# A change to a kernel

A Trainium2 kernel in raw Bass. Each change is traced through the code before it is run; then its result is given, and at the end why.

## The inputs

From the reference program:

~~~python
D_MODEL = 1024
BATCH = 1
SEQ = 256
DEPTH = 2
GRID_W = 64
CTX_LEN = 256
EPS = 1e-6
CONV_DIM = 512
CONV_K = 31
MLSTM_HEADS = 4
MLSTM_DIM = 1024
MLSTM_HEAD_DIM = MLSTM_DIM // MLSTM_HEADS
MLSTM_CHUNK = 64
M_INIT = -1e30
ATTN_HEADS = 8
ATTN_KV_HEADS = 2
ATTN_GROUP = ATTN_HEADS // ATTN_KV_HEADS
ATTN_HEAD_DIM = 64
ATTN_DIM = ATTN_HEADS * ATTN_HEAD_DIM
KV_DIM = ATTN_KV_HEADS * ATTN_HEAD_DIM
Q_BLOCK = 128
ROPE_THETA = 10000.0
D_FF = 2816
FFN_CONV_K = 3
N_BRANCH = 3
IN_SIZES = (2 * CONV_DIM, 3 * MLSTM_DIM, MLSTM_DIM, 4 * MLSTM_HEADS, ATTN_DIM, KV_DIM, KV_DIM, N_BRANCH * D_MODEL)
N_IN = sum(IN_SIZES)
HEAD_DIM = 64
ROT_DIM = HEAD_DIM // 4
ROPE_THETA_2 = 500000.0
DIFF_HEADS = 4
DIFF_VDIM = 2 * HEAD_DIM
SB_HEADS = 8
MOBA_HEADS = 8
MOBA_BLOCK = 256
MOBA_TOPK = 3
MOBA_Q_CHUNK = 64
FFN_DIM = 2816
NORM_EPS = 1e-6
DIFF_QK_W = DIFF_HEADS * 2 * HEAD_DIM
DIFF_W = DIFF_HEADS * DIFF_VDIM
SB_W = SB_HEADS * HEAD_DIM
MOBA_W = MOBA_HEADS * HEAD_DIM
def setup_inputs(seed=0):
    out = dict(first_inputs(seed))
    for name, value in second_inputs(seed + 1).items():
        if name != "x":
            out[name + "_2"] = value
    return out
def setup_inputs(seed=0):
    import zlib
    import numpy as np
    out = dict(_drawn_inputs(seed))
    spreads = {}
    factors = {'norm1_w': 4.37,
     'norm2_w': 4.007,
     'branch_gate_b': 8.0,
     'conv_dw_b': 3.169,
     'conv_ln_w': 6.954,
     'conv_ln_b': 5.573,
     'mlstm_norm_w': 8.0,
     'q_norm_w': 8.0,
     'k_norm_w': 8.0,
     'ffn_conv_b': 3.202,
     'diff_norm_g_2': 16.924,
     'g_ffn1_pre_2': 11.202,
     'g_ffn1_post_2': 22.498,
     'g_mix_post_2': 12.475,
     'g_ffn2_pre_2': 15.287,
     'g_ffn2_post_2': 30.911,
     'lam_q1_2': 2.833,
     'g_mix_pre_2': 3.004}
    for name, (base, spread) in spreads.items():
        noise = np.random.default_rng([zlib.crc32(name.encode()), seed]).standard_normal(out[name].shape)
        drawn = base * np.exp(spread * noise) if base else spread * noise
        out[name] = jnp.asarray(drawn.astype(out[name].dtype))
    for name, factor in factors.items():
        out[name] = (out[name] * factor).astype(out[name].dtype)
    return out
~~~

## The kernel

This version passes the check below. Parts that the changes do not touch are left out, as marked.

~~~python
from contextlib import ExitStack
import numpy as np
import concourse.bass as bass
from concourse import mybir
F32 = mybir.dt.float32
ACT = mybir.ActivationFunctionType
ALU = mybir.AluOpType
AX = mybir.AxisListType
P = 128
D = 1024
KD = D // P
SEQ = 256
CTX = 256
NT = CTX + SEQ
X0 = CTX
# ... lines 16 to 22 left out
HD = 256
QT = NT // P
AH = 8
DH = 64
FF = 2816
FK = FF // P
# ... lines 29 to 32 left out
GRID_W = 64
# ... lines 34 to 36 left out
EARLY, LATE = [0, 1, 2, 3], [4, 5, 6, 7, 8, 9, 10, 11]
MEAN_AT, VARIANCE_AT = 1, 4
DIFF_NORM_AT = [10, 12]
# ... lines 40 to 50 stand in the diff
O_AQ = O_G + 4 * HEADS
O_AK = O_AQ + AH * DH
O_AV = O_AK + 2 * DH
# ... lines 54 to 63 left out
def offsets(table):
    at, out = 0, {}
# ... lines 66 to 75 left out
def constants():
# ... lines 77 to 95 left out
    row, col = np.floor(t / GRID_W).astype(np.float32), (t % GRID_W).astype(np.float32)
# ... lines 97 to 117 left out
    put("pick", (i[:, None] % 32 == np.arange(2)[None, :]).astype(np.float32))
    return c
class Unit:
# ... lines 121 to 128 stand in the diff
        self.bank_at = self.slot_at = 0
        self.units, self.blocks, self.weights = {}, {}, []
        self.per_bank, self.per_slot = [0] * BANKS, [0] * RING
    def take_units(self, name, n):
        out = []
        for _ in range(n):
            b = self.bank_at % BANKS
            out.append(Unit(b, self.bank_uses[b], self.per_bank))
            self.bank_uses[b] += 1
            self.bank_at += 1
        self.units.setdefault(name, []).extend(out)
        return out
    def take_blocks(self, name, dram, n, cols, first=0):
# ... lines 142 to 148 stand in the diff
        self.weights.append((out, dram, first, cols))
        return out
    def gemm(self, name, dram, n_blocks, cols, n_units, first=0):
# ... lines 152 to 157 stand in the diff
        for b in range(n_blocks):
            self.gemm(name, dram, 1, cols, per_block, b)
            if b < len(chunks):
# ... lines 161 to 164 left out
def make_plan():
    plan = Plan()
# ... lines 167 to 225 left out
        for b, cols in enumerate((1536, 1536, 2048)):
# ... lines 227 to 238 left out
    plan.before2 = (list(plan.bank_uses), list(plan.slot_uses))
    plan.bank_at += -plan.bank_at % BANKS
    plan.slot_at += -plan.slot_at % RING
    plan.per_bank, plan.per_slot = [0] * BANKS, [0] * RING
    n_weights = len(plan.weights)
# ... lines 244 to 250 stand in the diff
        plan.take_units("lam", 1)
        plan.take_units("mpre", 1)
        plan.gemm("qk2", "qk2", 12, SLOT, 24)
# ... lines 254 to 274 left out
        plan.per_bank[b] = plan.bank_uses[b] - plan.before2[0][b]
    for s in range(RING):
        plan.per_slot[s] = plan.slot_uses[s] - plan.before2[1][s]
    plan.weights1, plan.weights2 = plan.weights[:n_weights], plan.weights[n_weights:]
# ... lines 279 to 302 left out
def piece_columns(ps):
    at, out = 0, []
# ... lines 305 to 308 left out
class Tally:
    def __init__(self, per):
        self.made, self.taken, self.per, self.layer = {}, {}, per, None
    def scaled(self, sem, n):
        return n if self.layer is None else n + self.layer * self.per[sem.name]
    def sent(self, sem):
        self.made[sem.name] = self.made.get(sem.name, 0) + 1
        return self.made[sem.name]
    def at(self, sem, n):
        return self.scaled(sem, n)
    def next(self, sem, n=1):
        self.taken[sem.name] = self.taken.get(sem.name, 0) + n
        return self.scaled(sem, self.taken[sem.name])
def build(nc, dram, out, plan, weights, per):
    ctx = ExitStack()
    with ctx:
        def sb(name, cols):
            return ctx.enter_context(nc.sbuf_tensor(name, [P, cols], F32))
        def sem(name):
            return ctx.enter_context(nc.semaphore(name))
        def cut(t, at, *dims):
            n = int(np.prod(dims))
            a = t[:, at:at + n]
            if len(dims) == 2:
                a = a.rearrange("p (a b) -> p a b", b=dims[1])
            if len(dims) == 3:
                a = a.rearrange("p (a b c) -> p a b c", b=dims[1], c=dims[2])
            return a
        res_t, h_t, ring_t = sb("residual", KD * NT), sb("normed", KD * NT), sb("weight_ring", RING * SLOT)
        res, hn = cut(res_t, 0, KD, NT), cut(h_t, 0, KD, NT)
# ... lines 339 to 346 stand in the diff
        def little(*dims):
            n = int(np.prod(dims))
            first = next(at)
# ... lines 350 to 354 left out
        s1, s2 = little(KD, 2), little(KD, 2)
        hpost = little(2 * KD)
# ... lines 357 to 364 left out
        ident, ones, bd = cst("ident", P), cst("ones", P), cst("bd", P)
# ... lines 366 to 373 left out
        vaug = cut(region_a, 8192, QT, HEADS, HD + 1)
        merged, oat = cut(region_a, 0, KD, NT), cut(region_a, 4096, 4, NT)
        hid = cut(region_a, 0, FK, NT)
# ... lines 377 to 382 stand in the diff
        upad = cut(region_b, 0, CK, 2, PADW)
        csig = cut(region_b, 2288, 2, NT)
        gbuf = cut(region_b, 3312, 6, NT)
# ... lines 386 to 397 left out
        fsil = cut(region_b, 2048, 2, NT)
# ... lines 399 to 402 left out
        bank = [ctx.enter_context(nc.psum_tensor(f"bank{b}", [P, 512], F32)) for b in range(BANKS)]
        conditions_landed, inputs_landed = sem("conditions_landed"), sem("inputs_landed")
        slot_landed = [sem(f"slot{s}_landed") for s in range(RING)]
        bank_full = [sem(f"bank{b}_full") for b in range(BANKS)]
        bank_free = [sem(f"bank{b}_free") for b in range(BANKS)]
        out_stored = sem("out_stored")
        act_step, dve_step = sem("act_step"), sem("dve_step")
        cc_cleared, silu_c, mod_ready, res_ready, sq_ready, post_sq = (sem(n) for n in (
            "cc_cleared", "silu_c", "mod_ready", "res_ready", "sq_ready", "post_sq"))
        sum_ready, rstd_ready, scaled, h_ready, h2_ready, gate_abs = (sem(n) for n in (
            "sum_ready", "rstd_ready", "scaled", "h_ready", "h2_ready", "gate_abs"))
        gate_ln, gate_am, v_room, warg_ready, w_exp, pw_ready = (sem(n) for n in (
            "gate_ln", "gate_am", "v_room", "warg_ready", "w_exp", "pw_ready"))
        hr_ready, hnorm_ready, asq_ready, ars_ready, ars_used, aqn_ready = (sem(n) for n in (
            "hr_ready", "hnorm_ready", "asq_ready", "ars_ready", "ars_used", "aqn_ready"))
        aqk_ready, amax_ready, aexp_ready, anorm_ready, zarg_ready, apt_ready = (sem(n) for n in (
            "aqk_ready", "amax_ready", "aexp_ready", "anorm_ready", "zarg_ready", "apt_ready"))
        apt_half, conv_done, lnx_ready, lsq_ready, lnr_ready, lnz_ready = (sem(n) for n in (
            "apt_half", "conv_done", "lnx_ready", "lsq_ready", "lnr_ready", "lnz_ready"))
        conv_h, merged_ready, cv_mid, silu_ready, hid_ready, lam_prod = (sem(n) for n in (
# ... lines 423 to 428 stand in the diff
            if i.__class__ is not int or i:
                n = n + i * step
            if per_layer and (l.__class__ is not int or l):
                n = n + l * per_layer
            return n
        def emptied(eng, u, l=0):
            eng.wait_ge(bank_free[u.bank], count(u, 0, l) + 1)
# ... lines 436 to 455 left out
        block = ctx.enter_context(nc.Block())
        @block.sync
        def _(sp):
# ... lines 459 to 472 stand in the diff
                    n = len(blocks)
                    looped = max(0, n // RING - 1)
                    if looped < 2 or any(where(blocks[j]) != where(blocks[j % RING]) for j in range(looped * RING)):
                        looped = 0
                    j = 0
                    while j < n:
                        if j == RING and looped:
                            with sp.Fori(0, looped) as i:
# ... lines 481 to 494 stand in the diff
            order2 = [b for blocks, *_ in plan.weights2 for b in blocks]
            last_in_slot = [[b for b in order1 if b.slot == s][-1] for s in range(RING)]
            last2 = [[b for b in order2 if b.slot == s][-1] for s in range(RING)]
# ... lines 498 to 504 stand in the diff
            def before1(p):
                return order1[p0 + p - RING], 0
            stream(plan.weights1[RING // 2:], before1)
# ... lines 508 to 514 left out
            def later_layer(l):
                def before(p):
# ... lines 517 to 523 left out
            sp.wait_ge(res_ready, DVE_RES)
            sp.dma_start(out, res[:, :, X0:NT]).then_inc(out_stored, 16)
            sp.wait_ge(out_stored, 16)
        @block.tensor
        def _(pe):
            T = Tally(per)
            def begin(u, i=0, l=0, step=1):
                n = count(u, i, l, step)
                if n.__class__ is not int or n > 0:
                    pe.wait_ge(bank_free[u.bank], n)
            def landed(b, i=0, l=0):
                pe.wait_ge(slot_landed[b.slot], (count(b, i, l) + 1) * 16)
            def tile(b, t, n=1):
                return ring_t[:, b.slot * SLOT + t * P:b.slot * SLOT + (t + n) * P]
# ... lines 538 to 544 left out
            def gemm(name, src, c0, c1, l=0, ready=None, after=None):
                units, blocks = plan.units[name], plan.blocks[name]
                n_full = len(blocks) // RING
                def body(i, first, n):
                    for r in range(n):
                        b = blocks[first + r]
                        landed(b, i, l)
                        for m in range(2):
                            u = units[2 * (first + r) + m]
                            begin(u, i, l)
                            product(bank[u.bank][:, 0:c1 - c0], b, m * KD, src, c0, c1,
                                    ready=(lambda k: pe.wait_ge(ready, T.next(ready)))
# ... lines 557 to 574 left out
            def down(name, src, c0, c1, ready, l=0, after=None):
                units, blocks = plan.units[name], plan.blocks[name]
                for m, u in enumerate(units):
                    begin(u, 0, l)
                    for half in range(2):
                        b = blocks[2 * m + half]
                        landed(b, 0, l)
                        mm = product(bank[u.bank][:, 0:c1 - c0], b, 0, src, c0, c1, 11, 11 * half, half == 0, half == 1,
                                     ready if m == 0 else None)
                    mm.then_inc(bank_full[u.bank], 1)
                    if after:
                        after(m)
            def column_sums(name, lhs, src_tiles, waits, l=0):
                u = plan.units[name][0]
                begin(u, 0, l)
                n = src_tiles[0].shape[-1]
                for k, s in enumerate(src_tiles):
                    for w in waits[k]:
                        pe.wait_ge(w, T.next(w))
                    mm = nc.tensor.matmul(bank[u.bank][:, 0:n], lhs, s, start=k == 0, stop=k == len(src_tiles) - 1)
                mm.then_inc(bank_full[u.bank], 1)
            def norm_sums(name, c0, l=0):
                column_sums(name, ones, [hn[:, k, c0:NT] for k in range(KD)], [[sq_ready]] * KD, l)
            def norm_sum(name, c0, l=0):
                column_sums(name, ones, [hn[:, 0, c0:NT]], [[sum_ready]], l)
# ... lines 600 to 748 left out
            for l in range(DEPTH):
# ... lines 750 to 784 left out
                for h, b in enumerate(plan.blocks[f"v{l}"]):
                    landed(b)
                    cols = tile(b, 0, 2 * KD).rearrange("p (m k c) -> p k m c", m=2, k=KD)
# ... lines 788 to 799 left out
                pe.wait_ge(gate_am, T.next(gate_am))
                for x, u in enumerate(plan.units[f"gateT{l}"]):
# ... lines 802 to 805 left out
                    mm.then_inc(bank_full[u.bank], 1)
                attention1(l, mlstm(l, full))
                merge([f"mg{l}.{b}" for b in range(3)], 0, c0, NT,
                      [(cacc, c0, NT, CK, lambda: pe.wait_ge(conv_h, T.next(conv_h, CK))),
# ... lines 810 to 814 left out
                def next_modulation(m):
                    if full and m < 5:
                        if m:
                            columns(l + 1, EARLY[m - 1])
# ... lines 819 to 829 stand in the diff
                begin(u, 0, l)
                pe.wait_ge(lam_prod, T.next(lam_prod))
                nc.tensor.matmul(bank[u.bank][:, 0:2], ones, lamp, start=True, stop=True).then_inc(bank_full[u.bank], 1)
# ... lines 833 to 835 left out
                for x, b in enumerate(plan.blocks["v2"]):
                    landed(b, 0, l)
                    cols = tile(b, 0, 2 * KD).rearrange("p (m k c) -> p k m c", m=2, k=KD)
                    for t in range(2):
# ... lines 840 to 845 left out
                        mm.then_inc(bank_full[u.bank], 1)
# ... lines 847 to 935 left out
        def _(act):
# ... lines 937 to 939 left out
            def table(name):
                if loaded[0] != name:
                    act.preload_act_table_set(name)
                    loaded[0] = name
            EXP_LN, SIGMOID, SILU = "natural_log_exp_and_others", "sigmoid_and_others", "silu_and_others"
            def full_bank(u, i=0, l=0, step=1):
                act.wait_ge(bank_full[u.bank], count(u, i, l, step) + 1)
            def step(ins):
                ins.then_inc(act_step, 1)
                return A.sent(act_step)
            def own(n):
                act.wait_ge(act_step, A.at(act_step, n))
            def rstd_of(u, n, width, dst, ready, l=0, scale=-0.5):
                table(EXP_LN)
                full_bank(u, 0, l)
                a_(dst, bank[u.bank][:, 0:n], ACT.Ln, bias=eps, scale=1.0 / width).then_inc(bank_free[u.bank], 1)
                act.wait_ge(bank_free[u.bank], count(u, 0, l) + 1)
                a_(dst, dst, ACT.Exp, scale=scale).then_inc(ready, 1)
# ... lines 958 to 1178 left out
            def layer2(l):
                def pre(name):
                    squares(lambda k: res[:, k, X0:NT], X0, lambda k: act.wait_ge(res_ready, A.next(res_ready)), sq_ready)
                    rstd_of(plan.units[name][0], SEQ, D, rstd[:, X0:NT], rstd_ready, l)
                def post(name, raw):
                    table(EXP_LN)
                    for m, u in enumerate(plan.units[raw]):
                        full_bank(u, 0, l)
# ... lines 1187 to 1203 stand in the diff
                pre("mpre")
                for m, u in enumerate(plan.units["qk2"]):
                    full_bank(u, 0, l)
                    a_(qk2[:, m, :], bank[u.bank][:, 0:SEQ], ACT.Copy).then_inc(bank_free[u.bank], 1)
# ... lines 1208 to 1212 left out
                def exps(n):
                    if n < 16:
                        act.wait_ge(amax_ready, A.next(amax_ready))
# ... lines 1216 to 1218 left out
                    else:
                        act.wait_ge(amax_ready, A.next(amax_ready))
# ... lines 1221 to 1223 left out
                def turned_copy(n):
                    if 3 <= n < 8:
                        full_bank(plan.units[f"o2.{(n - 2) // 2}"][0], 0, l)
                    if n >= 10 and n % 2 == 0:
                        act.wait_ge(apt_half, A.next(apt_half))
                    if n >= 9 and n % 2:
                        full_bank(plan.units[f"o2.{(n - 2) // 2}"][0], 0, l)
                    if n < 16:
                        u = plan.units[f"t2.{n}"][0]
                        full_bank(u, 0, l)
                        a_(pt2[:, n % 2, :], bank[u.bank][:, 0:W3], ACT.Copy).then_inc(bank_free[u.bank], 1)
                    else:
                        act.wait_ge(zarg_ready, A.next(zarg_ready))
                        a_(pt2[:, n % 2, :], au2[:, n % 2, :], ACT.Exp).then_inc(apt_ready, 1)
                for n in range(-2, 24):
# ... lines 1239 to 1242 left out
                    if n in DIFF_NORM_AT:
                        x = DIFF_NORM_AT.index(n)
                        if x:
                            act.wait_ge(ars_used, A.next(ars_used))
                        rstd_of(plan.units["dnorm"][x], 2 * SEQ, 2 * DH, rstd[:, :], ars_ready, l)
                A.next(apt_half)
                merge_gates([f"mg2.{b}" for b in range(3)], l, None, SEQ)
# ... lines 1250 to 1256 stand in the diff
            V = Tally(per)
            v = nc.vector
            def full_bank(u, i=0, l=0, step=1):
                dve.wait_ge(bank_full[u.bank], count(u, i, l, step) + 1)
            def step(ins):
                ins.then_inc(dve_step, 1)
                return V.sent(dve_step)
            def own(n):
                dve.wait_ge(dve_step, V.at(dve_step, n))
            def summed(k, c0):
                dve.wait_ge(post_sq, V.next(post_sq))
                if k > 1:
                    own(partial[0])
                if k:
                    ins = v.tensor_tensor(hn[:, 0, c0:NT], hn[:, 0, c0:NT], hn[:, k, c0:NT], ALU.add)
                    if k < KD - 1:
                        partial[0] = step(ins)
                    else:
                        ins.then_inc(sum_ready, 1)
            partial = [0]
            def own_residual():
                dve.wait_ge(res_ready, V.at(res_ready, V.made["res_ready"]))
            def norm1(l, c0, gain):
                dve.wait_ge(rstd_ready, V.next(rstd_ready))
                for k in range(KD):
                    for half, (a, b) in enumerate(((0, CTX), (X0, NT))):
                        if a < c0:
                            continue
                        ins = v.scalar_tensor_tensor(hn[:, k, a:b], res[:, k, a:b], gain[:, k, 1 - half:2 - half],
# ... lines 1286 to 1289 left out
            def add_residual(units, l, c0, gate, sums=True, after=None):
                for m, u in enumerate(units):
# ... lines 1292 to 1295 left out
                    ins = v.scalar_tensor_tensor(res[:, m, X0:NT], bank[u.bank][:, X0 - c0:NT - c0],
# ... lines 1297 to 1544 left out
            for l in range(DEPTH):
# ... lines 1546 to 1580 left out
                def taps(j):
                    for tap in (0, 2):
                        for n in (2 * j, 2 * j + 1):
# ... lines 1584 to 1588 left out
                            dst, src = segs(cv[:, n % 4, 0:w]), segs(bank[u.bank][:, 0:w])
                            a, b = (slice(1, SEQ), slice(0, SEQ - 1)) if tap == 0 else (slice(0, SEQ - 1), slice(1, SEQ))
                            ins = v.scalar_tensor_tensor(dst[:, :, a], src[:, :, b], p1(l, "fcw", 3 * n + tap),
# ... lines 1592 to 1594 left out
                            else:
                                ins.then_inc(bank_free[u.bank], 1)
                def product_of(j):
                    dve.wait_ge(silu_ready, V.next(silu_ready))
                    emptied(dve, plan.units[f"up{l}"][2 * j])
                    v.tensor_tensor(hid[:, j, c0:NT], cv[:, (2 * j) % 4, 0:w], fsil[:, j % 2, 0:w], ALU.mult
                                    ).then_inc(hid_ready, 1)
# ... lines 1602 to 1611 left out
            def layer2(l):
                X = slice(X0, NT)
                def pre(gain):
                    dve.wait_ge(rstd_ready, V.next(rstd_ready))
                    own_residual()
# ... lines 1617 to 1625 stand in the diff
                        v.tensor_tensor(res[:, k, X], res[:, k, X], yb[:, k, :], ALU.add).then_inc(res_ready, 1)
                        V.sent(res_ready)
                    for k in range(KD):
                        last = step(v.scalar_tensor_tensor(yb[:, k, :], yb[:, k, :], gain(k), rstd[:, X],
                                                           ALU.mult, ALU.mult))
                        if k:
# ... lines 1632 to 1651 stand in the diff
                pre("mpre")
                emptied(dve, plan.units["qk2"][-1], l)
                for x, u in enumerate(plan.units["rope2"]):
# ... lines 1655 to 1658 left out
                    v.tensor_tensor(t, bank[u.bank][:, :].rearrange("p (a c) -> p a c", a=2),
                                    cst("sin2", SEQ).unsqueeze(1).to_broadcast(both), ALU.mult).then_inc(bank_free[u.bank], 1)
                    last = step(v.tensor_tensor(q, q, cst("cos2", SEQ).unsqueeze(1).to_broadcast(both), ALU.mult))
                    own(last)
                    v.tensor_tensor(q, q, t, ALU.add).then_inc(rope_ready, 1)
                    V.sent(rope_ready)
                    dve.wait_ge(rope_ready, V.at(rope_ready, V.made["rope_ready"]))
# ... lines 1666 to 1682 left out
                def finish(n):
                    if n < 16:
# ... lines 1685 to 1691 left out
                        if n < 8:
# ... lines 1693 to 1697 left out
                            for q in range(2):
                                ins = v.scalar_tensor_tensor(x[:, q, :], y[:, q, :], r0[:, q:q + 1], x[:, q, :],
# ... lines 1700 to 1726 left out
                for n in range(-2, 24):
                    if n - 1 in DIFF_NORM_AT:
                        x = DIFF_NORM_AT.index(n - 1)
                        y = ob2[:, 2 * x:2 * x + 2, :]
                        dve.wait_ge(ars_ready, V.next(ars_ready))
# ... lines 1732 to 1745 left out
                        y = ob2[:, 2 * x:2 * x + 2, :]
                        v.tensor_tensor(dsq[:, x], y, y, ALU.mult).then_inc(asq_ready, 1)
                store(11)
# ... lines 1749 to 1757 stand in the diff
    a = w.reshape(k // P, P, m // (m_tiles * P), m_tiles, P)
    return np.ascontiguousarray(a.transpose(2, 1, 3, 0, 4)).reshape(m // (m_tiles * P), P, m_tiles * k)
def moving(w):
    k, m = w.shape
    a = w.reshape(2, k // (2 * P), P, m // 512, 512)
    return np.ascontiguousarray(a.transpose(3, 0, 2, 1, 4)).reshape(m // 256, P, 2 * k)
def halves(w):
# ... lines 1765 to 1770 stand in the diff
def beside(gate, proj):
    return np.concatenate([tiles(gate, 1), tiles(proj, 1)], axis=2)
def columns(v):
# ... lines 1774 to 1776 left out
def layouts(inp):
# ... lines 1778 to 1826 left out
    for l in range(DEPTH):
# ... lines 1828 to 1839 left out
        layer = {"qk2": tiles(np.concatenate([dq, dk, mq, mk, sq, sk], axis=1), 2),
                 "v2": tiles(np.concatenate([dv, sv, mv], axis=1), 2),
                 "wo2": tiles(f["w_out_2"][l], 2)}
        for b, key in enumerate(("w_diff_o_2", "w_sb_o_2", "w_moba_o_2")):
# ... lines 1844 to 1856 stand in the diff
    import concourse.bacc as bacc
    from concourse.bass_utils import run_bass_kernel_spmd as run
    nc = bacc.Bacc("TRN2", target_bir_lowering=False, num_devices=1)
    arrays, w = layouts(inputs)
    feeds, dram, weights = {}, {}, {}
    for name, a in arrays.items():
        feeds[f"in_{name}"] = a
        dram[name] = nc.dram_tensor(f"in_{name}", a.shape, F32, kind="ExternalInput").ap()
# ... lines 1865 to 1873 left out
~~~

## The check

Each version is built for the chip and then run in the instruction-level simulator with its race detector on. The run must end, and the outputs must be finite and agree with the reference within bounds. A version can fail by a data race, a semaphore race, a deadlock, NaN or inf, wrong values, a read of memory that it has not written, or a refusal by the build. The simulator fills memory that was never written with NaN and refuses most reads of bytes that still belong to an earlier tile.

## Change 1, to the kernel above

~~~diff
--- before.py
+++ after.py
@@ -40,11 +40,15 @@
 RING = 4
 SLOT = 2048
 BANKS = 8
-PER_LAYER = {"sq_ready": 3 * KD, "post_sq": 3 * KD, "sum_ready": 3, "rstd_ready": 6, "h2_ready": 3 * KD,
+SUM_RING = 3
+HALF_TILES = [4, 4, 3]
+PER_LAYER = {"sums_made": 272, "sums_used": 68, "one_copied": 52, "hid2_ready": 2 * FK, "silu_ready": 2 * FK, "turned_ready": 32,
+             "mix_step": 104, "chunk_done": 16,
+             "sq_ready": 3 * KD, "post_sq": KD + 6, "last_sq": 2, "sum_ready": 3, "rstd_ready": 6, "h2_ready": 3 * KD,
              "res_ready": 3 * KD, "lam_prod": 1,
              "rope_ready": 8, "amax_ready": 24, "aexp_ready": 40, "anorm_ready": 20, "zarg_ready": 8,
              "apt_ready": 8, "apt_half": 8, "asq_ready": 2, "ars_ready": 2, "ars_used": 1, "ob_ready": 1,
-             "merged_ready": KD, "act_step": 8, "dve_step": 127}
+             "merged_ready": KD, "act_step": 8, "dve_step": 117}
 O_CONV, O_Q, O_K, O_V = 0, 2 * CONV, 2 * CONV + D, 2 * CONV + 2 * D
 O_O = O_V + D
 O_G = O_O + D
@@ -121,8 +125,11 @@
     def __init__(self, bank, n, per):
         self.bank, self.n, self.per = bank, n, per
 class Block:
-    def __init__(self, slot, n, per):
-        self.slot, self.n, self.per, self.after = slot, n, per, None
+    def __init__(self, slot, n, per, cols):
+        self.slot, self.n, self.per, self.cols, self.after = slot, n, per, cols, None
+class Chunk:
+    def __init__(self, n):
+        self.n = n
 class Plan:
     def __init__(self):
         self.bank_uses, self.slot_uses = [0] * BANKS, [0] * RING
@@ -142,7 +149,7 @@
         out = []
         for _ in range(n):
             s = self.slot_at % RING
-            out.append(Block(s, self.slot_uses[s], self.per_slot))
+            out.append(Block(s, self.slot_uses[s], self.per_slot, cols))
             self.slot_uses[s] += 1
             self.slot_at += 1
         self.blocks.setdefault(name, []).extend(out)
@@ -152,6 +159,13 @@
         units, blocks = self.take_units(name, n_units), self.take_blocks(name, dram, n_blocks, cols, first)
         for b, block in enumerate(blocks):
             block.after = units[((b + 1) * n_units + n_blocks - 1) // n_blocks - 1]
+    def paired_down(self, name, first_chunk):
+        units = self.take_units(name, KD)
+        blocks = self.take_blocks(name, name, 3 * KD // 2, SLOT)
+        for b, block in enumerate(blocks):
+            p, c = divmod(b, 3)
+            block.cols = 4 * HALF_TILES[c] * P
+            block.after = units[2 * p + 1] if c == 2 else Chunk(first_chunk + 2 * p + c)
     def rows(self, l, c):
         self.gemm(f"rows{l}.{c}", f"ada{l}", 2, SLOT, 1, 2 * c)
     def with_chunks(self, name, dram, n_blocks, cols, per_block, l, chunks):
@@ -244,7 +258,7 @@
     for f in (1, 2):
         plan.take_units(f"f{f}pre", 1)
         plan.gemm(f"f{f}up", f"f{f}up", 22, SLOT, 44)
-        plan.gemm(f"f{f}dn", f"f{f}dn", 16, 11 * P, KD)
+        plan.paired_down(f"f{f}dn", KD * (f - 1))
         plan.take_units(f"f{f}post", 1)
         if f == 2:
             break
@@ -339,8 +353,10 @@
         par, con = sb("parameters", NPAR), sb("constants", NCON)
         region_a, region_b = sb("region_a", 12304), sb("region_b", 7680)
         osig_t, cacc_t = sb("region_o", KD * NT), sb("conv_sum", CK * NT)
-        gA, aT, emT = sb("gate_max", NT), sb("gate_columns", NT), sb("floor_columns", NT)
-        qa_t, va_t = sb("attn_qk", 5 * NT), sb("attn_v", QT * P)
+        mixer_t = sb("mixer_small", 9 * NT)
+        gA, aT, emT = (mixer_t[:, i * NT:(i + 1) * NT] for i in range(3))
+        qa_t, va_t = mixer_t[:, 3 * NT:8 * NT], mixer_t[:, 8 * NT:9 * NT]
+        wsum = cut(mixer_t, 0, SUM_RING, 3, NT)
         rstd = sb("rstd", NT)
         small, silu_t = sb("small", 480), sb("silu_c", KD * 32)
         at = iter(range(0, 480))
@@ -377,6 +393,8 @@
         qk2, vt2 = cut(region_a, 0, 24, SEQ), cut(region_a, 6144, 2, 12 * P)
         ob2 = cut(region_a, 9216, 12, SEQ)
         hid2 = cut(region_a, 0, FK, SEQ)
+        hid2_t = [cut(region_a, FK * SEQ + i * FK // 2 * P, FK // 2, P) for i in range(3)]
+        mix2, one2 = cut(region_b, 3072, 2, 4 * P), cut(region_b, 4096, 2, P)
         osig, cacc = cut(osig_t, 0, KD, NT), cut(cacc_t, 0, CK, NT)
         merged2, yb = cut(osig_t, 0, KD, SEQ), cut(osig_t, 2048, KD, SEQ)
         qa, va = cut(qa_t, 0, 5, NT), cut(va_t, 0, QT, P)
@@ -423,6 +441,9 @@
             "conv_h", "merged_ready", "cv_mid", "silu_ready", "hid_ready", "lam_prod"))
         rope_ready, ob_ready = (sem(n) for n in (
             "rope_ready", "ob_ready"))
+        sums_made, sums_used, one_copied, hid2_ready, turned_ready, mix_step, chunk_done = (sem(n) for n in (
+            "sums_made", "sums_used", "one_copied", "hid2_ready", "turned_ready", "mix_step", "chunk_done"))
+        last_sq = sem("last_sq")
         def count(use, i=0, l=0, step=1):
             per_layer = use.per[use.bank if isinstance(use, Unit) else use.slot]
             n = use.n
@@ -459,14 +480,18 @@
             loads = [(par[:, :], dram["par"]), (cc, dram["cc"]), (con[:, :], dram["con"]),
                      (res[:, :, 0:CTX], dram["ctx"]), (res[:, :, X0:NT], dram["x"])]
             def wait_done(b, i=0, i_step=0, l=0):
-                sp.wait_ge(bank_full[b.after.bank], count(b.after, i, l, i_step) + 1)
-            def load(b, name, j, cols, l=None):
+                if isinstance(b.after, Chunk):
+                    sp.wait_ge(chunk_done, b.after.n + l * per["chunk_done"] + 1)
+                else:
+                    sp.wait_ge(bank_full[b.after.bank], count(b.after, i, l, i_step) + 1)
+            def load(b, name, j, l=None):
                 src = weights[name][j] if l is None else weights[name][l * N_BLOCKS[name] + j]
-                sp.dma_start(ring_t[:, b.slot * SLOT:b.slot * SLOT + cols], src).then_inc(slot_landed[b.slot], 16)
+                sp.dma_start(ring_t[:, b.slot * SLOT:b.slot * SLOT + b.cols], src[:, 0:b.cols]
+                             ).then_inc(slot_landed[b.slot], 16)
             def span(b, turn):
                 return turn.after.n - b.after.n
             def where(b):
-                return b.after.bank
+                return None if isinstance(b.after, Chunk) else b.after.bank
             def stream(segments, previous, l=None):
                 p = 0
                 for blocks, array, first, cols in segments:
@@ -481,14 +506,14 @@
                                 for r in range(RING):
                                     b = blocks[r]
                                     wait_done(b, i, span(b, blocks[r + RING]), 0 if l is None else l)
-                                    load(blocks[r], array, (i + 1) * RING + (first + r), cols, l)
+                                    load(blocks[r], array, (i + 1) * RING + (first + r), l)
                             j += looped * RING
                             p += looped * RING
                             continue
                         before, lb = previous(p)
                         if before is not None:
                             wait_done(before, 0, 0, lb)
-                        load(blocks[j], array, first + j, cols, l)
+                        load(blocks[j], array, first + j, l)
                         j += 1
                         p += 1
             order1 = [b for blocks, *_ in plan.weights1 for b in blocks]
@@ -498,7 +523,7 @@
             for dst, src in loads[:2]:
                 sp.dma_start(dst, src).then_inc(conditions_landed, 16)
             for j in range(RING):
-                load(order1[j], "ada0", j, SLOT)
+                load(order1[j], "ada0", j)
             for dst, src in loads[2:]:
                 sp.dma_start(dst, src).then_inc(inputs_landed, 16)
             p0 = RING
@@ -819,11 +844,82 @@
                         if m < 4:
                             rows(l + 1, EARLY[m])
                 down(f"dn{l}", hid, c0, NT, lambda j: pe.wait_ge(hid_ready, T.next(hid_ready)), after=next_modulation)
+            def run(out_ap, lhs, rhs, n, start, stop):
+                for k in range(n):
+                    mm = nc.tensor.matmul(out_ap, lhs(k), rhs(k), start=start and k == 0, stop=stop and k == n - 1)
+                return mm
+            def seven(x, b, y_bank, x_bank, n, act, begins, ends, l):
+                s = x % SUM_RING
+                def quarter(q):
+                    return lambda k: tile(b, q * n + k)
+                def summed(i):
+                    return lambda k: wsum[:, s, i, k * P:(k + 1) * P]
+                def col(bank_, i):
+                    return bank_[:, i * P:(i + 1) * P]
+                landed(b, 0, l)
+                act.wait("b11")
+                run(col(y_bank, 0), quarter(0), act.b11, n, begins, False)
+                act.wait("b21")
+                run(col(y_bank, 1), quarter(1), act.b21, n, False, False)
+                pe.wait_ge(sums_made, T.next(sums_made, 2))
+                act.wait("t3")
+                run(col(y_bank, 3), quarter(2), act.t3, n, False, False)
+                pe.wait_ge(sums_made, T.next(sums_made))
+                act.wait("t2")
+                y_last = run(col(y_bank, 2), summed(1), act.t2, n, False, ends)
+                pe.wait_ge(sums_made, T.next(sums_made))
+                run(col(x_bank, 1), summed(2), act.b22, n, begins, False)
+                run(col(x_bank, 0), summed(0), act.t1, n, False, False).then_inc(sums_used, 1)
+                act.wait("t4")
+                return y_last, run(col(x_bank, 2), quarter(3), act.t4, n, False, ends)
+            class Halves:
+                def __init__(self, src, t1, t2, t4, k0, n, c0, wait):
+                    self.b11, self.b21 = (lambda k: src[:, k0 + k, c0:c0 + P]), (lambda k: src[:, k0 + n + k, c0:c0 + P])
+                    self.t3 = lambda k: src[:, k0 + k, c0 + P:c0 + 2 * P]
+                    self.b22 = lambda k: src[:, k0 + n + k, c0 + P:c0 + 2 * P]
+                    self.t1, self.t2, self.t4 = t1, t2, t4
+                    self.wait = wait
             def ffn(f, l):
                 norm_sums(f"f{f}pre", X0, l)
-                gemm(f"f{f}up", hn, X0, NT, l, ready=h2_ready)
-                down(f"f{f}dn", hid2, 0, SEQ, lambda j: emptied(pe, plan.units[f"f{f}up"][2 * j + 1], l), l)
-                norm_sum(f"f{f}post", X0, l)
+                base = (f - 1) * (FK + 3 * KD // 2)
+                units, blocks = plan.units[f"f{f}up"], plan.blocks[f"f{f}up"]
+                def up_wait(what):
+                    if what in ("b11", "b21"):
+                        pe.wait_ge(h2_ready, T.next(h2_ready, KD // 2))
+                    else:
+                        pe.wait_ge(turned_ready, T.next(turned_ready, 2 if what == "t3" else 1))
+                for j, b in enumerate(blocks):
+                    y, x = units[2 * j], units[2 * j + 1]
+                    begin(y, 0, l)
+                    begin(x, 0, l)
+                    act = Halves(hn, lambda k: hn[:, k, 0:P], lambda k: hn[:, 4 + k, 0:P], lambda k: hn[:, k, P:2 * P],
+                                 0, KD // 2, X0, up_wait if j == 0 else lambda what: None)
+                    y_last, x_last = seven(base + j, b, bank[y.bank], bank[x.bank], KD // 2, act, True, True, l)
+                    y_last.then_inc(bank_full[y.bank], 1)
+                    x_last.then_inc(bank_full[x.bank], 1)
+                def down_wait(n):
+                    def wait(what):
+                        if what in ("b11", "b21"):
+                            pe.wait_ge(hid2_ready, T.next(hid2_ready, n))
+                        else:
+                            pe.wait_ge(turned_ready, T.next(turned_ready, 2 if what == "t3" else 1))
+                    return wait
+                units, blocks = plan.units[f"f{f}dn"], plan.blocks[f"f{f}dn"]
+                for p in range(KD // 2):
+                    y, x = units[2 * p], units[2 * p + 1]
+                    begin(y, 0, l)
+                    begin(x, 0, l)
+                    for c, n in enumerate(HALF_TILES):
+                        act = Halves(hid2, lambda k, c=c: hid2_t[0][:, 4 * c + k, :], lambda k, c=c: hid2_t[1][:, 4 * c + k, :],
+                                     lambda k, c=c: hid2_t[2][:, 4 * c + k, :], 8 * c, n, 0,
+                                     down_wait(n) if p == 0 else lambda what: None)
+                        y_last, x_last = seven(base + FK + 3 * p + c, blocks[3 * p + c], bank[y.bank], bank[x.bank], n, act,
+                                               c == 0, c == 2, l)
+                        if c < 2:
+                            x_last.then_inc(chunk_done, 1)
+                    y_last.then_inc(bank_full[y.bank], 1)
+                    x_last.then_inc(bank_full[x.bank], 1)
+                column_sums(f"f{f}post", ones, [hn[:, k, X0:NT] for k in (0, 1, 6, 7)], [[sum_ready], [], [last_sq], []], l)
             def layer2(l):
                 ffn(1, l)
                 u = plan.units["lam"][0]
@@ -1187,17 +1283,33 @@
                         a_(hn[:, m, X0:NT], bank[u.bank][:, 0:SEQ], ACT.Square).then_inc(post_sq, 1)
                         a_(yb[:, m, :], bank[u.bank][:, 0:SEQ], ACT.Copy).then_inc(bank_free[u.bank], 1)
                     rstd_of(plan.units[name][0], SEQ, D, rstd[:, X0:NT], rstd_ready, l)
+                def first_product(j, y, before):
+                    full_bank(y, 0, l)
+                    if before is not None:
+                        emptied(act, before, l)
+                    a_(one2[:, j % 2, :], bank[y.bank][:, 0:P], ACT.Copy).then_inc(one_copied, 1)
                 def up(name):
                     table(SILU)
+                    units = plan.units[name]
                     for j in range(FK):
-                        u = plan.units[name][2 * j]
-                        full_bank(u, 0, l)
+                        first_product(j, units[2 * j], units[2 * j - 4] if j >= 2 else None)
+                        emptied(act, units[2 * j + 1], l)
                         if j >= 2:
-                            emptied(act, plan.units[name][2 * j - 3], l)
-                        a_(fsil[:, j % 2, 0:SEQ], bank[u.bank][:, 0:SEQ], ACT.Silu).then_inc(bank_free[u.bank], 1)
+                            act.wait_ge(hid2_ready, A.next(hid2_ready))
+                        a_(fsil[:, j % 2, 0:SEQ], mix2[:, j % 2, 0:SEQ], ACT.Silu).then_inc(silu_ready, 1)
+                    A.next(hid2_ready, 2)
+                def post_pairs(name, raw):
+                    table(EXP_LN)
+                    units = plan.units[raw]
+                    for p in range(KD // 2):
+                        first_product(p, units[2 * p], units[2 * p - 4] if p >= 2 else None)
+                        emptied(act, units[2 * p + 1], l)
+                        a_(hn[:, 2 * p:2 * p + 2, X0:NT], yb[:, 2 * p:2 * p + 2, :], ACT.Square
+                           ).then_inc(post_sq if p < KD // 2 - 1 else last_sq, 1)
+                    rstd_of(plan.units[name][0], SEQ, D, rstd[:, X0:NT], rstd_ready, l)
                 pre("f1pre")
                 up("f1up")
-                post("f1post", "f1dn")
+                post_pairs("f1post", "f1dn")
                 u = plan.units["lam"][0]
                 full_bank(u, 0, l)
                 a_(lame, bank[u.bank][:, 0:2], ACT.Exp).then_inc(bank_free[u.bank], 1)
@@ -1250,7 +1362,7 @@
                 post("mpost", "wo2")
                 pre("f2pre")
                 up("f2up")
-                post("f2post", "f2dn")
+                post_pairs("f2post", "f2dn")
             layers(act, A, layer2)
         @block.vector
         def _(dve):
@@ -1617,9 +1729,82 @@
                     for k in range(KD):
                         v.scalar_tensor_tensor(hn[:, k, X], res[:, k, X], p2(l, gain, k), rstd[:, X], ALU.mult, ALU.mult
                                                ).then_inc(h2_ready, 1)
+                        V.sent(h2_ready)
+                paired = []
+                for f in (1, 2):
+                    paired += [(b, KD // 2) for b in plan.blocks[f"f{f}up"]]
+                    paired += [(b, HALF_TILES[c % 3]) for c, b in enumerate(plan.blocks[f"f{f}dn"])]
+                def sums(x):
+                    b, n = paired[x]
+                    if x >= SUM_RING:
+                        dve.wait_ge(sums_used, V.next(sums_used))
+                    dve.wait_ge(slot_landed[b.slot], (count(b, 0, l) + 1) * 16)
+                    a11, a12, a21, a22 = (ring_t[:, b.slot * SLOT + q * n * P:b.slot * SLOT + (q + 1) * n * P] for q in range(4))
+                    s1, s2, s4 = (wsum[:, x % SUM_RING, i, 0:n * P] for i in range(3))
+                    v.tensor_tensor(s1, a21, a22, ALU.add).then_inc(sums_made, 1)
+                    first = V.sent(sums_made)
+                    v.tensor_tensor(a21, a11, a21, ALU.subtract).then_inc(sums_made, 1)
+                    V.sent(sums_made)
+                    dve.wait_ge(sums_made, V.at(sums_made, first))
+                    v.tensor_tensor(s2, s1, a11, ALU.subtract).then_inc(sums_made, 1)
+                    dve.wait_ge(sums_made, V.at(sums_made, V.sent(sums_made)))
+                    v.tensor_tensor(s4, a12, s2, ALU.subtract).then_inc(sums_made, 1)
+                    V.sent(sums_made)
+                def halves(src, k0, n, c0, t1, t2, t4):
+                    b11, b12 = src[:, k0:k0 + n, c0:c0 + P], src[:, k0:k0 + n, c0 + P:c0 + 2 * P]
+                    b21, b22 = src[:, k0 + n:k0 + 2 * n, c0:c0 + P], src[:, k0 + n:k0 + 2 * n, c0 + P:c0 + 2 * P]
+                    v.tensor_tensor(t1, b12, b11, ALU.subtract).then_inc(turned_ready, 1)
+                    first = V.sent(turned_ready)
+                    v.tensor_tensor(b12, b22, b12, ALU.subtract).then_inc(turned_ready, 1)
+                    V.sent(turned_ready)
+                    dve.wait_ge(turned_ready, V.at(turned_ready, first))
+                    v.tensor_tensor(t2, b22, t1, ALU.subtract).then_inc(turned_ready, 1)
+                    dve.wait_ge(turned_ready, V.at(turned_ready, V.sent(turned_ready)))
+                    v.tensor_tensor(t4, b21, t2, ALU.subtract).then_inc(turned_ready, 1)
+                    V.sent(turned_ready)
+                def mix_y(j, y, dst):
+                    dve.wait_ge(one_copied, V.next(one_copied))
+                    full_bank(y, 0, l)
+                    seg = dst.rearrange("p (s c) -> p s c", c=P)
+                    v.tensor_tensor(seg[:, 0:2], bank[y.bank][:, P:3 * P].rearrange("p (s c) -> p s c", c=P),
+                                    one2[:, j % 2, :].unsqueeze(1).to_broadcast([P, 2, P]), ALU.add).then_inc(mix_step, 1)
+                    dve.wait_ge(mix_step, V.at(mix_step, V.sent(mix_step)))
+                    v.tensor_tensor(seg[:, 2], bank[y.bank][:, 3 * P:4 * P], seg[:, 1], ALU.add).then_inc(bank_free[y.bank], 1)
+                def mix_x(y, x, dst):
+                    full_bank(x, 0, l)
+                    seg = dst.rearrange("p (s c) -> p s c", c=P)
+                    dve.wait_ge(bank_free[y.bank], count(y, 0, l) + 1)
+                    v.tensor_tensor(seg[:, 1:4:2], seg[:, 1:3], bank[x.bank][:, 0:P].unsqueeze(1).to_broadcast([P, 2, P]),
+                                    ALU.add).then_inc(mix_step, 1)
+                    dve.wait_ge(mix_step, V.at(mix_step, V.sent(mix_step)))
+                    v.tensor_tensor(dst[:, P:3 * P], bank[x.bank][:, P:3 * P], dst[:, P:3 * P], ALU.add
+                                    ).then_inc(bank_free[x.bank], 1)
+                def post_pairs(f, gain):
+                    name, base = f"f{f}dn", (f - 1) * (FK + 3 * KD // 2) + FK
+                    units = plan.units[name]
+                    for p in range(KD // 2):
+                        for c in range(3):
+                            if 3 * p + c + 2 < 3 * KD // 2:
+                                sums(base + 3 * p + c + 2)
+                        if p:
+                            mix_x(units[2 * p - 2], units[2 * p - 1], yb[:, 2 * p - 2:2 * p, :].rearrange("p a c -> p (a c)"))
+                        mix_y(p, units[2 * p], yb[:, 2 * p:2 * p + 2, :].rearrange("p a c -> p (a c)"))
+                        if p >= 2:
+                            if p > 2:
+                                own(partial[0])
+                            dve.wait_ge(post_sq, V.next(post_sq, 2 if p == 2 else 1))
+                            ins = v.tensor_tensor(hn[:, 0:2, X], hn[:, 0:2, X], hn[:, 2 * p - 2:2 * p, X], ALU.add)
+                            if p < KD // 2 - 1:
+                                partial[0] = step(ins)
+                            else:
+                                ins.then_inc(sum_ready, 1)
+                    mix_x(units[6], units[7], yb[:, 6:8, :].rearrange("p a c -> p (a c)"))
+                    rescaled(gain)
                 def post(raw, gain):
                     for k in range(KD):
                         summed(k, X0)
+                    rescaled(gain)
+                def rescaled(gain):
                     dve.wait_ge(rstd_ready, V.next(rstd_ready))
                     def add(k, scaled_at):
                         own(scaled_at)
@@ -1632,20 +1817,36 @@
                             add(k - 1, last - 1)
                     add(KD - 1, last)
                 def up(name):
+                    base = (int(name[1]) - 1) * (FK + 3 * KD // 2)
+                    dve.wait_ge(h2_ready, V.at(h2_ready, V.made["h2_ready"]))
+                    halves(hn, 0, KD // 2, X0, hn[:, 0:4, 0:P], hn[:, 4:8, 0:P], hn[:, 0:4, P:2 * P])
+                    def product_of(j):
+                        dve.wait_ge(silu_ready, V.next(silu_ready))
+                        v.tensor_tensor(hid2[:, j, :], fsil[:, j % 2, 0:SEQ], mix2[:, j % 2, SEQ:2 * SEQ], ALU.mult
+                                        ).then_inc(hid2_ready, 1)
+                        V.sent(hid2_ready)
+                        for c, n in enumerate(HALF_TILES):
+                            if j == 8 * c + 2 * n - 1:
+                                dve.wait_ge(hid2_ready, V.at(hid2_ready, V.made["hid2_ready"]))
+                                halves(hid2, 8 * c, n, 0, *(t[:, 4 * c:4 * c + n, :] for t in hid2_t))
+                    units = plan.units[name]
                     for j in range(FK):
-                        g, u = plan.units[name][2 * j:2 * j + 2]
-                        emptied(dve, g, l)
-                        full_bank(u, 0, l)
-                        v.tensor_tensor(hid2[:, j, :], fsil[:, j % 2, 0:SEQ], bank[u.bank][:, 0:SEQ], ALU.mult
-                                        ).then_inc(bank_free[u.bank], 1)
+                        sums(base + j + 2)
+                        mix_y(j, units[2 * j], mix2[:, j % 2, :])
+                        if j:
+                            product_of(j - 1)
+                        mix_x(units[2 * j], units[2 * j + 1], mix2[:, j % 2, :])
+                    product_of(FK - 1)
                 last = step(v.tensor_scalar(hpost[:, 0:KD], p2(l, "f1post", 0, KD), 0.5, None, ALU.mult))
                 last = step(v.tensor_scalar(hpost[:, KD:2 * KD], p2(l, "f2post", 0, KD), 0.5, None, ALU.mult))
                 last = step(v.tensor_scalar(dgain, p2(l, "dg"), p2(l, "omli"), None, ALU.mult))
                 own(last)
                 v.tensor_tensor(lamp, p2(l, "lamv", 0, 2), p2(l, "lamv", 2, 2), ALU.mult).then_inc(lam_prod, 1)
+                sums(0)
+                sums(1)
                 pre("f1pre")
                 up("f1up")
-                post("f1dn", lambda k: hpost[:, k:k + 1])
+                post_pairs(1, lambda k: hpost[:, k:k + 1])
                 emptied(dve, plan.units["lam"][0], l)
                 own(step(v.tensor_tensor(lam, lame[:, 1:2], lame[:, 0:1], ALU.subtract)))
                 own(step(v.tensor_tensor(lam, lam, p2(l, "li"), ALU.subtract)))
@@ -1749,9 +1950,12 @@
                 V.next(apt_ready, 2)
                 merge([f"mg2.{b}" for b in range(3)], l, 0, merged2, SEQ)
                 post("wo2", lambda k: p2(l, "mpost", k))
+                sums(FK + 3 * KD // 2)
+                sums(FK + 3 * KD // 2 + 1)
                 pre("f2pre")
                 up("f2up")
-                post("f2dn", lambda k: hpost[:, KD + k:KD + k + 1])
+                post_pairs(2, lambda k: hpost[:, KD + k:KD + k + 1])
+                V.next(sums_used, SUM_RING)
             layers(dve, V, layer2)
 def tiles(w, m_tiles):
     k, m = w.shape
@@ -1765,6 +1969,13 @@
     k, m = w.shape
     a = w.reshape(2, k // (2 * P), P, m // P, P)
     return np.ascontiguousarray(a.transpose(3, 0, 2, 1, 4)).reshape(2 * (m // P), P, k // 2)
+def paired_rows(w):
+    k, m = w.shape
+    a = w.reshape(k // P, P, m // (2 * P), 2, P).transpose(2, 1, 3, 0, 4)
+    out = np.zeros((m // (2 * P), 3, P, SLOT), np.float32)
+    for c, n in enumerate(HALF_TILES):
+        out[:, c, :, 0:4 * n * P] = a[:, :, :, 8 * c:8 * c + 2 * n].reshape(m // (2 * P), P, 4 * n * P)
+    return out.reshape(3 * m // (2 * P), P, SLOT)
 def interleaved(a, b):
     k, m = a.shape
     return np.stack([a.reshape(k, m // P, P), b.reshape(k, m // P, P)], axis=2).reshape(k, 2 * m)
@@ -1844,13 +2055,13 @@
             layer[f"mg2.{b}"] = beside(g[:, b * D:(b + 1) * D], f[key][l])
         for n in (1, 2):
             layer[f"f{n}up"] = tiles(interleaved(f[f"ffn{n}_wg_2"][l], f[f"ffn{n}_wu_2"][l]), 2)
-            layer[f"f{n}dn"] = halves(f[f"ffn{n}_wd_2"][l])
+            layer[f"f{n}dn"] = paired_rows(f[f"ffn{n}_wd_2"][l])
         for name, a in layer.items():
             second.setdefault(name, []).append(a)
     w |= {name: np.concatenate(parts) for name, parts in second.items()}
     arrays["par"] = par
     return arrays, w
-N_BLOCKS = {"f1up": 22, "f2up": 22, "f1dn": 16, "f2dn": 16, "qk2": 12, "v2": 6, "wo2": 4, "mg2.0": 8, "mg2.1": 8,
+N_BLOCKS = {"f1up": 22, "f2up": 22, "f1dn": 12, "f2dn": 12, "qk2": 12, "v2": 6, "wo2": 4, "mg2.0": 8, "mg2.1": 8,
             "mg2.2": 8}
 DVE_RES = KD + 3 * KD * DEPTH
 def kernel(**inputs):
~~~

### Trace

1. Hunks in order.
- Constants: `SUM_RING = 3`, `HALF_TILES = [4, 4, 3]`, new `PER_LAYER` counts, `dve_step` 127 to 117.
- `Block` carries `cols`; `Chunk` and `paired_down` added; f1dn/f2dn become 12 blocks.
- `mixer_t` (9·NT) replaces gA, aT, emT, qa, va; `wsum` aliases it.
- `hid2_t` in region_a; `mix2`, `one2` in region_b; eight semaphores.
- SP: `wait_done` handles `Chunk`; `load` uses `b.cols`.
- PE: `seven`, new `ffn`. ACT: `first_product`, `up`, `post_pairs`. DVE: `sums`, `halves`, `mix_y`, `mix_x`, `post_pairs`, `up`.
- Host: `paired_rows`, `N_BLOCKS`.

2. Space. Old 3·512 + 5·512 + QT·P = 512 gives 4608 columns; `mixer_t` is 9·512 = 4608. `wsum` is 3·3·512 = 4608. `hid2_t` starts at 22·256 = 5632 and ends at 5632 + 3·11·128 = 9856, under 12304. `fsil` ends at 3072, `mix2` at 4096, `one2` at 4352, under 7680. No growth.

3. Algebra. Quarters of a slot: `tiles(.., 2)` is m, k, c, so q0..q3 = A11, A12, A21, A22. `sums` makes S1 = A21+A22, A21 becomes A11−A21, S2 = S1−A11, S4 = A12−S2. `halves` makes T1 = B12−B11, B12 becomes B22−B12, T2 = B22−T1, T4 = B21−T2. Bank y holds A11·B11, A12·B21, S2·T2, S3·T3; bank x holds S1·T1, S4·B22, A22·T4. `mix_y`: seg0 = C11, seg1 = U2, seg2 = U2+S3·T3. `mix_x`: seg1 = U2+P5, seg3 = U3+P5 = C22, then seg1 += S4·B22 = C12 and seg2 += A22·T4 = C21. With T4's sign flipped the plus is right. For up, m0 is gate and m1 is up, matching Silu on `[0:SEQ]` and the product on `[SEQ:2*SEQ]`.

4. Down layout. `paired_rows` takes k tiles 8c..8c+2n: 0–7, 8–15, 16–21, as m, k, c with 4nP columns: 2048, 2048, 1536. `tile(b, q*n+k)` agrees, and `load` moves only `b.cols`, so no unread tail matters.

5. PSUM bits. Does a False start on y's second column accumulate on stale data? The first product of y has `start=begins`; the Trainium skill's PSUM page says it clears the whole bank's bits for the written quadrants, and a later unflagged matmul on other columns overwrites, then adds. M is 128, so all quadrants are cleared. Bank x starts with column 1 likewise. In down only c = 0 begins. On hardware, `stop` has no effect per that page. Column 3 of x is never written and never read: `mix_x` reads 0:P and P:3P only.

6. Counts per layer. Sevens: (22+12)·2 = 68, so sums_made 272 and sums_used 68. DVE takes x = 3..67, which is 65, plus `V.next(sums_used, SUM_RING)` = 68. one_copied (22+4)·2 = 52. mix_step 2·52 = 104. turned_ready (4+12)·2 = 32; PE takes 2+1+1 for each. hid2_ready 44; ACT takes 20+2 per up, PE 8+8+6. silu_ready 44. post_sq 8+3·2; last_sq 2. chunk_done 2·4·2 = 16. dve_step: a removed `summed` chain had 6 steps and the new one has 1, so 2·5 = 10 less: 117. All agree.

7. `sums` ordering. x = 3 waits sums_used 1, which rides on the last S1 product of use 0, issued after S2 and S4 products; the TensorE page gives program-order completion. S2 waits S1, S4 waits S2. PE reads quarter 2 after sums_made rose by 2. Can the DMA reload the slot under DVE? The block's release is x's last product or chunk_done, both after PE's fourth sums_made. Closed.

8. Deadlock in up. `sums(j+2)` needs block j+2, which needs use j−2 finished, and use j−1 for the ring. At j = 1, sums(3) needs use 0: it needs sums(0), halves, and free banks, all earlier on DVE. At j = 21, sums(23) is down block 1, needing up block 19 released and use 20; pair 20's banks were freed by mix of pair 16. `mix_y(j)` waits one_copied j; ACT gets there after Silu j−1, which needs `mix_x(j-1)` and product j−3, both already issued. Closed.

9. Down. p = 0: sums 2, 3, 4 wait uses −, 0, 1 of the chunk sequence; PE needs hid2 halves, made in `product_of` at j = 7, 15, 21. Eight down units fill eight distinct banks whose prior users were all mixed in up. At p = 3 only sums(11) is issued. Chunk p, c numbers 2p+c, with first 8 for f2, match issue order. SP: block 5 ends on a unit while block 1 is a Chunk, so `where` differs and `looped = 0`; no span is taken of a Chunk. Closed.

10. Buffer reuse. `mix2[j%2]` is rewritten at j+2, after `product_of(j)` waited Silu j. `one2[j%2]` is rewritten after bank_free of y(j−2), incremented by the second `mix_y` op, which waited on the first. `fsil` waits hid2_ready for j−2. The y bank is read by ACT first and by DVE only after one_copied, so the two never collide there. `mix_x` waits y's own bank_free before reading seg2. Each tensor_tensor has one PSUM input.

11. In-place `seg[:, 1:4:2]` from `seg[:, 1:3]`: seg1 onto itself, seg2 into seg3; no element is read after being written by another. Shapes [P, 2, 128] agree.

12. hn: T1, T2, T4 sit in columns 0:256, tiles 0–3, 4–7, 0–3, clear of X. The halves wait h2_ready through `V.made`, 8 for f1 and 24 for f2 with the new `V.sent`. Whether the first network also increments h2_ready is in left-out lines; `norm1` has one signature and no semaphore argument, and the printed lines show no such increment. No fault is shown.

13. post_pairs sums: p = 2 waits 2 squares and adds tiles 2:4; p = 3 waits 1 and adds 4:6 after `own`. PE adds tiles 0, 1, then 6, 7 after last_sq. All eight squares enter. `rescaled` reads yb after rstd_ready, which follows every bank_free of x through ACT.

14. Layer boundary: sums(0) rewrites `wsum` without a ring wait, but DVE has already waited on the last pair's bank_full. The alias with first-network tables is crossed only after that network's residual is finished. sums(34) and sums(35) wait uses 31 and 32.

15. Weighing: no fault follows from the printed lines. The riskiest access is DVE's in-place write of quarter 2 in the weight slot, closed by `pe.wait_ge(sums_made, T.next(sums_made, 2))` and by the release riding on x's last product. Residual risk is the unseen h2_ready use and the stepped slice. The forecast is a pass.

Verdict before the run: it passes the check (chance of passing: 82 in 100).

### Result

The version passed the check. It also gave the right result on a Trainium2 chip.

## Why change 1 passed

A near version failed with a data race:

~~~text
RaceCondition: Single-core race (core 0)
READ(normed) without proper synchronization with prior op WRITE(normed) which is DVE instruction #1318, but this READ is only synchronized with DVE instructions through #1316.
[cut]
~~~

From that version to this one:

~~~diff
--- before.py
+++ after.py
@@ -859,16 +859,16 @@
                 landed(b, 0, l)
                 act.wait("b11")
-                run(col(y_bank, 0), quarter(0), act.b11, n, begins, ends)
+                run(col(y_bank, 0), quarter(0), act.b11, n, begins, False)
                 act.wait("b21")
-                run(col(y_bank, 1), quarter(1), act.b21, n, False, ends)
+                run(col(y_bank, 1), quarter(1), act.b21, n, False, False)
                 pe.wait_ge(sums_made, T.next(sums_made, 2))
                 act.wait("t3")
-                run(col(y_bank, 3), quarter(2), act.t3, n, False, ends)
+                run(col(y_bank, 3), quarter(2), act.t3, n, False, False)
                 pe.wait_ge(sums_made, T.next(sums_made))
                 act.wait("t2")
                 y_last = run(col(y_bank, 2), summed(1), act.t2, n, False, ends)
                 pe.wait_ge(sums_made, T.next(sums_made))
-                run(col(x_bank, 1), summed(2), act.b22, n, begins, ends)
-                run(col(x_bank, 0), summed(0), act.t1, n, False, ends).then_inc(sums_used, 1)
+                run(col(x_bank, 1), summed(2), act.b22, n, begins, False)
+                run(col(x_bank, 0), summed(0), act.t1, n, False, False).then_inc(sums_used, 1)
                 act.wait("t4")
                 return y_last, run(col(x_bank, 2), quarter(3), act.t4, n, False, ends)
@@ -1730,4 +1730,5 @@
                         v.scalar_tensor_tensor(hn[:, k, X], res[:, k, X], p2(l, gain, k), rstd[:, X], ALU.mult, ALU.mult
                                                ).then_inc(h2_ready, 1)
+                        V.sent(h2_ready)
                 paired = []
                 for f in (1, 2):
@@ -1818,4 +1819,5 @@
                 def up(name):
                     base = (int(name[1]) - 1) * (FK + 3 * KD // 2)
+                    dve.wait_ge(h2_ready, V.at(h2_ready, V.made["h2_ready"]))
                     halves(hn, 0, KD // 2, X0, hn[:, 0:4, 0:P], hn[:, 4:8, 0:P], hn[:, 0:4, P:2 * P])
                     def product_of(j):
~~~

The tight place is the start of DVE's `up`. `pre` writes `hn[:, k, X]` for the eight tiles, and the first `halves(hn, 0, KD // 2, X0, ...)` reads those columns on the same engine, then rewrites some in place. `dve.wait_ge(h2_ready, V.at(h2_ready, V.made["h2_ready"]))` holds that read until all eight writes have completed. `V.sent(h2_ready)` supplies its target: 8 at f1, 24 at f2, because `pre("mpre")` adds eight more, plus the layer term.

The near version lacked both lines. Its message names a READ of `normed`, the tensor behind `hn`, against DVE write #1318, with synchronisation only through #1316. It does not name the reader; that is likely a `halves` subtraction, since PE already waits `h2_ready` for 4 and 4 before its reads. The changed `stop` arguments order no DVE access to `hn`.

The rule is in the code's own waits and on the Trainium skill's VectorE page: the DRAIN does not make a same-engine read-after-write safe, and stale reads were measured on trn2. The near version on a chip is not run; this version gave the right result there.

The trace in hindsight. Step 12 decided it: it quotes the wait "through V.made, 8 for f1 and 24 for f2", and both recount correctly. It does not say why a DVE read needs a wait on DVE's own writes, and step 15 ranks the weight-slot rewrite as riskiest instead. Steps 6 and 9 also recount: 272, 68, 104, 32 and 117, and blocks 5 and 1 differ, so `looped = 0`. Step 12 on other `h2_ready` increments and step 14 on "first-network tables" rested on left-out lines. The pass settles both for the checked build, along with step 15's stepped slice.

To carry over. When a change makes an engine read in place what its own earlier instructions wrote for another engine, check that a wait or an explicit drain covers those writes and, where the wait is on its own completion semaphore, that its tally counts every one of those increments.
